# A change to a kernel

A Trainium2 kernel in raw Bass. Each change is traced through the code before it is run; then its result is given, and at the end why.

## The inputs

From the reference program:

~~~python
D_MODEL = 1024
BATCH = 1
SEQ = 512
DEPTH = 4
N_MIXERS = 3
N_MLA_LAYERS = (DEPTH + 2) // 3
N_SWA_LAYERS = (DEPTH + 1) // 3
N_FOX_LAYERS = DEPTH // 3
BLOCK = 128
NEG_INF = -1e30
RMS_EPS = 1e-6
LN_EPS = 1e-5
DEEPNORM_ALPHA = (2 * DEPTH) ** 0.25
DEEPNORM_BETA = (8 * DEPTH) ** -0.25
MLA_HEADS = 16
MLA_NOPE_DIM = 64
MLA_ROPE_DIM = 32
MLA_V_DIM = 64
MLA_Q_RANK = 384
MLA_KV_RANK = 256
ROPE_THETA = 10000.0
MLA_WIDTH = MLA_HEADS * MLA_V_DIM
MLA_IN = MLA_Q_RANK + MLA_KV_RANK + MLA_ROPE_DIM + MLA_WIDTH
SWA_Q_HEADS = 16
SWA_KV_HEADS = 4
SWA_GROUP = SWA_Q_HEADS // SWA_KV_HEADS
SWA_HEAD_DIM = 64
WINDOW = 128
SWA_WIDTH = SWA_Q_HEADS * SWA_HEAD_DIM
SWA_KV_WIDTH = SWA_KV_HEADS * SWA_HEAD_DIM
SWA_IN = 2 * SWA_WIDTH + 2 * SWA_KV_WIDTH
FOX_HEADS = 16
FOX_HEAD_DIM = 64
FOX_WIDTH = FOX_HEADS * FOX_HEAD_DIM
FOX_IN = 4 * FOX_WIDTH + FOX_HEADS
DEPTH_2 = 1
HEAD_DIM = 64
MIX_WIDTH = D_MODEL
GROUP_WIDTH = MIX_WIDTH // 4
CONV_WIDTH = 3
IDX_HEADS = 8
def setup_inputs(seed=0):
    out = dict(first_inputs(seed))
    for name, value in second_inputs(seed + 1).items():
        if name != "x":
            out[name + "_2"] = value
    return out
def setup_inputs(seed=0):
    import zlib
    import numpy as np
    out = dict(_drawn_inputs(seed))
    spreads = {}
    factors = {'mla_q_norm': 8.0, 'mla_kv_norm': 8.0, 'swa_sinks': 7.72, 'g_ple_2': 23.548}
    for name, (base, spread) in spreads.items():
        noise = np.random.default_rng([zlib.crc32(name.encode()), seed]).standard_normal(out[name].shape)
        drawn = base * np.exp(spread * noise) if base else spread * noise
        out[name] = jnp.asarray(drawn.astype(out[name].dtype))
    for name, factor in factors.items():
        out[name] = (out[name] * factor).astype(out[name].dtype)
    return out
~~~

## The kernel

This version passes the check below. Parts that the changes do not touch are left out, as marked.

~~~python
from contextlib import ExitStack
import numpy as np
import concourse.bass as bass
from concourse import mybir
F32 = mybir.dt.float32
F32R = mybir.dt.float32r
I32 = mybir.dt.int32
ALU = mybir.AluOpType
ACT = mybir.ActivationFunctionType
P = 128
S = 512
T = S // P
D = 1024
# ... lines 14 to 21 left out
HEADS = 16
# ... lines 23 to 31 left out
TOPK = min(256, S // 4)
# ... lines 33 to 37 left out
RING = 4
RAW = 3
LEAD = 3
UNIT = 1024
CAUSAL_KEYS = [128, 256, 384, 512]
WINDOW_KEYS = [128, 256, 256, 256]
VF_PARTS = [(0, 3), (3, 6), (6, 8)]
FOX_VALUES = {-1: 1, 2: 2, 5: 3}
OUT_ORDER = (0, 1, 2, 3, 6, 7, 4, 5)
# ... lines 47 to 52 stand in the diff
    units = []
    def tile(name, src, c0, n=P):
        units.append((name, KD, n, [(None, 0, n, reads(src, c0, c0 + n))], 0))
    def values(src, c0):
        for half in range(2):
            units.append(("v", KD // 2, 256, [(None, 0, 256, reads(src[half * 512:(half + 1) * 512, :], c0, c0 + 256))], 0))
# ... lines 59 to 61 left out
    def mla(j):
# ... lines 63 to 71 left out
        def rope(g):
            units.append(("q_rope", QR // P, P, [(None, ROPE * n, ROPE, reads(wq, (4 * g + h) * QH + HD, (4 * g + h + 1) * QH))
                                                 for n, h in enumerate((0, 2, 1, 3))], 0))
# ... lines 75 to 156 left out
    for lo, hi in ((0, KF_A), (KF_A, KF)):
# ... lines 158 to 162 left out
    rows("ple_proj", w["w_ple_proj_2"][0], 2)
    return units
def build(nc, w, consts, out):
    units = plan_units(w)
    ctx = ExitStack()
    with ctx:
        def sb(name, shape, dt=F32):
            return ctx.enter_context(nc.sbuf_tensor(name, shape, dt))
        def sem(name):
            return ctx.enter_context(nc.semaphore(name))
        XTh, XTl = sb("XTh", [P, KD, S], F32R), sb("XTl", [P, KD, S], F32R)
        OTh, OTl = sb("OTh", [P, KD, S], F32R), sb("OTl", [P, KD, S], F32R)
        QKh, QKl = sb("QKh", [P, 8, S], F32R), sb("QKl", [P, 8, S], F32R)
        AB = sb("AB", [P, 8192])
        x_tok = AB[:, 0:T * D].rearrange("p (t n) -> p t n", t=T)
        V = sb("V", [P, T, 256])
        VV = [V, sb("V_odd", [P, T, 256])]
        G = sb("G", [P, 8, S])
        PB = AB[:, T * D:8192]
        misc = sb("misc", [P, 1152])
        w_raw = sb("w_raw", [P, RAW, UNIT])
        w_hi, w_lo = sb("w_hi", [P, RING, UNIT], F32R), sb("w_lo", [P, RING, UNIT], F32R)
        ident = sb("ident", [P, P])
        swap_halves = sb("swap_halves", [P, P])
        zmask = sb("zmask", [P, S])
        ones = sb("ones", [P, P])
        otmp = sb("otmp", [P, S])
        mx, nb, rs, es, ri = (sb(n, [P, 2, 8]) for n in ("mx", "nb", "rs", "es", "ri"))
        sink, nsink = sb("sink", [P, HEADS]), sb("nsink", [P, HEADS])
# ... lines 192 to 207 left out
        banks = ctx.enter_context(nc.psum_tensor("banks", [P, 8, S], F32))
        bank = [banks[:, i, :] for i in range(8)]
# ... lines 210 to 217 left out
        YT = PB[:, 2048:3072]
        HT = [YT, PB[:, 3072:4096]]
        SBP = [[AB[:, 2560 + 2560 * b + 1280 * x:2560 + 2560 * b + 1280 * (x + 1)] for x in range(2)] for b in range(2)]
        PTP = [AB[:, 1280 * x:1280 * (x + 1)] for x in range(2)]
        raw_in = [sem(f"raw_in{i}") for i in range(RAW)]
        fixed = sem("fixed")
        hi_done = sem("hi_done")
        lo_done = sem("lo_done")
# ... lines 226 to 237 left out
        y_done = sem("y_done")
# ... lines 239 to 244 left out
        xt_hi, xt_lo = sem("xt_hi"), sem("xt_lo")
        x_in = [sem(f"x_in{t}") for t in range(T)]
        cst, pool_cst = sem("cst"), sem("pool_cst")
        vec_in = [sem(f"vec_in{i}") for i in range(6)]
        rope_in = [sem(f"rope_in{j}") for j in range(2)]
# ... lines 250 to 258 stand in the diff
        sq_done = sem("sq_done")
        c_tmp, c_hi, c_lo = sem("c_tmp"), sem("c_hi"), sem("c_lo")
        kr_done = sem("kr_done")
        rope_done = sem("rope_done")
        pool_s1 = sem("pool_s1")
        fx, fx_m, fz_done = sem("fx"), sem("fx_m"), sem("fz_done")
        idx_s, idx_r, idx_f = sem("idx_s"), sem("idx_r"), sem("idx_f")
        pool_r, pool_d = sem("pool_r"), sem("pool_d")
        ple_sg = sem("ple_sg")
# ... lines 268 to 273 left out
        fin = sem("fin")
        out_done = sem("out_done")
# ... lines 276 to 295 left out
        slot_at, raw_at, fix_at, n_fix = [0] * RAW, [], [], 0
        for u, unit in enumerate(units):
            slot_at[u % RAW] += 16 * len(unit[3])
            raw_at.append(slot_at[u % RAW])
            n_fix += 2 * unit[4]
            fix_at.append(n_fix)
        def view(t, u, ring):
            _, nk, ncol, _, _ = units[u]
            return t[:, u % ring, 0:nk * ncol].rearrange("p (k n) -> p k n", k=nk)
# ... lines 305 to 308 left out
        class Head:
            def __init__(self, q, k, rows, vb, v, keys, scale, bias, dst, gate=None, sink=None, sel=False, packed=0):
                self.q, self.k, self.rows, self.vb, self.v, self.keys, self.scale = q, k, rows, VV[vb], v, keys, scale
                self.bias, self.dst, self.gate, self.sink, self.sel, self.p0 = bias, dst, gate, sink, sel, packed
# ... lines 313 to 320 left out
        class Pair:
# ... lines 322 to 337 left out
            def s_col(self, t):
                ts = next(ts for ts in self.s_chunks if t in ts)
                return sum(self.keys[u] for u in ts[:ts.index(t)])
# ... lines 341 to 344 left out
        def causal(h):
            return lambda t: zmask[:, S - CAUSAL_KEYS[t]:S]
        def mla_pairs():
            return [Pair(3 + i % 2, i % 3, i // 2 % 2, [(i % 2 * 2 + x) * HD for x in range(2)], CAUSAL_KEYS, MLA_SCALE,
                         lambda t, x: zmask[:, S - CAUSAL_KEYS[t]:S], (OTh, OTl, MLA_OUT[i]), gate=i,
                         rope=(QKl if i % 2 else QKh)[:, 5 + i // 2 % 2, :]) for i in range(HEADS // 2)]
# ... lines 351 to 354 left out
        def fox_pairs():
            return [Pair(i % 3, 3 + i % 3, i // 2 % 2, [(i % 2 * 2 + x) * HD for x in range(2)], CAUSAL_KEYS, SCALE,
                         lambda t, x: zmask[:, S - CAUSAL_KEYS[t]:S], (OTh, OTl, i), gate=i,
                         aug=(QKl if i // 2 % 2 else QKh, ROPE * (i % 2), i // 2)) for i in range(HEADS // 2)]
        def rel_pairs():
            return [Pair(p, 4 + p, 1 - p // 2, [(p % 2 * 2 + x) * HD for x in range(2)], CAUSAL_KEYS, SCALE,
                         lambda t, x, p=p: G[:, (2 * p + x + 4) % 8, S - CAUSAL_KEYS[t]:S],
# ... lines 362 to 364 left out
        RELU = [PB[:, S * i:S * i + S] for i in range(4)]
        IW = PB[HD:HD + IDX_HEADS, 0:S]
# ... lines 367 to 373 left out
        COS, SIN = misc[:, 0:S], misc[:, S:2 * S]
        RA, RB = AB[:, 7680:8192], G[:, 7, :]
        SQ = [PB[:, S * i:S * (i + 1)] for i in range(5)]
        DV = [AB[:, 6656:7168], AB[:, 7168:7680]]
        SG = [PB[:, 0:512], PB[:, 512:1024]]
        Y3 = V[:, :, :].rearrange("p a b -> p (a b)")
# ... lines 380 to 387 stand in the diff
        @block.tensor
        def _(pe):
            c = Count()
            def three(o, ah, al, bh, bl, first, last):
                nc.tensor.matmul(o, ah, bh, start=first, stop=False, skip_group_check=True)
                nc.tensor.matmul(o, ah, bl, start=False, stop=False, skip_group_check=True)
                return nc.tensor.matmul(o, al, bh, start=False, stop=last, skip_group_check=True)
            def unit(name):
                assert units[c.u][0] == name, (name, units[c.u][0])
                pe.wait_ge(lo_done, c.u + 1)
                h, l = view(w_hi, c.u, RING), view(w_lo, c.u, RING)
                c.u += 1
                return h, l
            def begin(n=0):
                g = c.g + n
                if g in place:
                    return bank[place[g]]
                if g >= 2:
                    pe.wait_ge(bank_free[g % 2], g // 2)
                return bank[PROJ + g % 2]
# ... lines 408 to 417 left out
            def columns(part, lo, hi, first, last):
                h, l, o, n0 = part
                nk, m = h.shape[1], h.shape[2]
                for k in range(nk):
                    mm = three(o[0:m, lo - n0:hi - n0], h[:, k, :], l[:, k, :], XTh[:, k, lo:hi], XTl[:, k, lo:hi],
# ... lines 423 to 426 left out
            def tile(name, n0=0):
# ... lines 428 to 431 left out
                else:
                    h, l = unit(name)
                    mm = columns((h, l, begin(), n0), n0, S, True, True)
# ... lines 435 to 437 left out
            def open_half(name, n0=0):
# ... lines 439 to 441 left out
                h, l = unit(name)
                part = (h, l, begin(n), n0)
                columns(part, 256, S, True, False)
# ... lines 445 to 474 left out
            def values(head=0):
                parts = [unit("v"), unit("v")]
                for half in range(2):
                    o = begin()
                    for t in (2 * half, 2 * half + 1):
                        ts = slice(t * P, (t + 1) * P)
                        for k in range(KD):
                            h, l = parts[k // 4]
                            mm = three(o[:, 256 * (t % 2):256 * (t % 2) + 256], XTh[:, k, ts], XTl[:, k, ts],
# ... lines 484 to 488 left out
            def attention(heads, between=None):
                a0 = c.head
                def scores(i):
                    hd, a = heads[i], a0 + i
                    r = slice(0, hd.rows)
# ... lines 494 to 497 left out
                    for t in (0, 2, 1, 3):
                        if t != 2 and a:
                            pe.wait_ge(s_free, 3 * (a - 1) + S_BANK[t] + 1)
                        ts = slice(t * P, (t + 1) * P)
                        ks = slice((t + 1) * P - hd.keys[t], (t + 1) * P)
                        mm = three(bank[S_BANK[t]][:, S_COL[t]:S_COL[t] + hd.keys[t]],
                                   QKh[r, hd.q, ts], QKl[r, hd.q, ts], QKh[r, hd.k, ks], QKl[r, hd.k, ks], True, True)
# ... lines 505 to 540 left out
            def pair_attention(pairs, fill, ahead):
                a0, n_pairs = c.pair, len(pairs)
                t_first = [c.tch + 2 * len(pairs[0].t_chunks) * i for i in range(n_pairs)]
                def scores(i, ch):
# ... lines 545 to 558 left out
                    for t in pr.s_chunks[ch]:
                        ts, ks, cols = at(t)
# ... lines 561 to 566 left out
                    for t in pr.s_chunks[ch]:
                        ts, ks, cols = at(t)
# ... lines 569 to 653 left out
            def row_step(k, t, src, part, first, last):
                for half in range(2):
                    ah, al = src(k, slice(t * P, (t + 1) * P))
                    hs = slice(half * S, (half + 1) * S)
                    mm = three(bank[2 * t + half][:, :], ah, al, part[0][:, 0, hs], part[1][:, 0, hs], first, last)
                return mm
# ... lines 660 to 674 left out
            def out_rows(name, n, src, first=True, last=True, turned=None, turn_at=None, chunk_at=None, early=None):
# ... lines 676 to 702 left out
                parts = []
# ... lines 704 to 706 left out
                for n_row, t in enumerate(ROWS):
                    for i in range(held):
# ... lines 709 to 713 left out
                        if i == held - 1:
                            mm.then_inc(y_done, 1)
# ... lines 716 to 735 left out
            def of(*tiles):
                return lambda k, ts: (tiles[0][:, k, ts], tiles[1][:, k, ts])
            def mla(j):
# ... lines 739 to 774 left out
                def swapped(g):
                    pe.wait_ge(swap_made, 2)
# ... lines 777 to 790 left out
                def vals(g):
                    h, l = kv[-1]
                    for half in range(2):
                        o = begin()
                        for t in (2 * half, 2 * half + 1):
                            ts = slice(t * P, (t + 1) * P)
# ... lines 797 to 835 left out
            pe.wait_ge(ident_in, 16)
# ... lines 837 to 872 left out
            def value_part(o, t, n):
                ts = slice(t * P, (t + 1) * P)
# ... lines 875 to 902 left out
            def fill(i, pos):
                if i == -2:
                    if pos == 0:
# ... lines 906 to 910 left out
                        for t in range(T):
                            mm = nc.tensor.matmul(o[0:HEADS, t * P:S], FT[:, t, :], TRI[:, 0:S - t * P], start=(t == 0),
# ... lines 913 to 926 left out
            pair_attention(fox_pairs(), fill, lambda k: out_ahead("out", of(OTh, OTl), k))
            out_rows("out", KD, of(OTh, OTl), turned=lambda t: x_tok[:, t, :], turn_at=TURNS["ln"], early=early_ln("c", "c", "c"))
# ... lines 929 to 942 left out
            def idx_block(n):
                t, h0 = 1 + n // 2, n % 2 * 4
                keys = CAUSAL_KEYS[t]
                qs = slice((t - 1) * P, t * P)
# ... lines 947 to 950 left out
                for half in range(2):
                    for p, (qp, kp) in enumerate(((QKh, QKh), (QKh, QKl), (QKl, QKh))):
                        for x in range(2):
                            r = slice(HD * x, HD * x + HD)
                            mm = nc.tensor.matmul(bank[2 * half + x][:, 0:keys], qp[r, h0 // 2 + half, qs], kp[r, 4, 0:keys],
# ... lines 956 to 983 left out
            def src(k, ts):
                return OTh[:, OUT_ORDER[k], ts], OTl[:, OUT_ORDER[k], ts]
# ... lines 986 to 991 left out
            def ple_step(k, t):
                row_step(k, t, of(XTh, XTl), ple[k], k == 0, False)
            def ple_early(turn):
                for k in range(4):
                    ple.append(unit("ple_gate"))
# ... lines 997 to 1003 left out
            for lo, hi in ((0, KF_A), (KF_A, KF)):
# ... lines 1005 to 1008 left out
                out_rows("down", hi - lo, lambda k, ts: (ff_dst[lo + k][0][:, ff_dst[lo + k][2], ts],
                                                         ff_dst[lo + k][1][:, ff_dst[lo + k][2], ts]),
# ... lines 1011 to 1024 left out
            src = of(XTh, XTl)
            for k in range(4):
                gone.append(mid(row_step(k, ROWS[3], src, ple[k], k == 0, False)))
            for k in range(4, KD - 2):
                part = unit("ple_gate")
                for t in range(T):
                    mm = row_step(k, t, src, part, False, False)
# ... lines 1032 to 1049 stand in the diff
                    project(t - 1)
            project(T - 1)
            gone.extend([(y_done, c.tile)] * 4)
        NU = len(gone)
        @block.sync
        def _(sp):
            sp.dma_start(ident[:, :], consts["ident"]).then_inc(ident_in, 16)
            def tokens(t):
                sp.dma_start(x_tok[:, t, :], w["x"][0, t * P:(t + 1) * P, :]).then_inc(x_in[t], 16)
            tokens(ROWS[0])
            tokens(ROWS[1])
            conv0 = next(u for u, x in enumerate(units) if x[0] == "conv")
            def bias_rows(h):
                for q in range(4):
                    src = scratch[h].rearrange("q l -> (q l)")[P - 1 - 32 * q:P - 1 - 32 * q + 32 * (REL_L - 1)]
                    sp.dma_start(G[32 * q:32 * q + 32, h, :], src.rearrange("(q l) -> q l", l=REL_L - 1)[:, 0:S]).then_inc(rel_in, 16)
            for u in range(NU):
                if u >= RAW:
                    sp.wait_ge(lo_done, u - RAW + 1)
# ... lines 1069 to 1071 left out
                for k, c0, n, src in units[u][3]:
                    dst = view(w_raw, u, RAW)
# ... lines 1074 to 1076 left out
                        dst = dst[:, k, c0:c0 + n]
                        if len(src.shape) == 3:
                            dst = dst.rearrange("p (h c) -> p h c", c=HD)
                    sp.dma_start(dst, src).then_inc(raw_in[u % RAW], 16)
                if u == conv0:
                    sp.wait_ge(rel_dma, 16 * 8)
# ... lines 1083 to 1092 stand in the diff
            def split(u):
                if u >= NU:
                    return
                act.wait_ge(raw_in[u % RAW], raw_at[u])
                if units[u][4]:
                    act.wait_ge(fixed, fix_at[u])
                if u >= RING:
                    act.wait_ge(*gone[u - RING])
                nc.scalar.activation(view(w_hi, u, RING), view(w_raw, u, RAW), ACT.Copy).then_inc(hi_done, 1)
            def early():
                split(c.u + LEAD)
                c.early = True
            def advance(n=1):
                for _ in range(n):
                    if not c.early:
                        split(c.u + LEAD)
                    c.early = False
                    c.u += 1
            def vectors(i, *names):
                groups_stored(act, c.g)
                for n, v in enumerate(names):
                    act.dma_start(vec[n], v.partition_broadcast(P)).then_inc(vec_in[i], 16)
            def group():
                act.wait_ge(grp, c.g + 1)
                c.g += 1
                return bank[place.get(c.g - 1, PROJ + (c.g - 1) % 2)]
# ... lines 1119 to 1123 left out
            def pair(slot):
                o = group()
                hi(QKh[0:HD, slot, :], o[0:HD, :])
                hi(QKh[0:HD, slot + 1, :], o[HD:P, :])
            def doubled(slot):
                o = group()
                for n in range(2):
                    for x in range(2):
                        hi(QKh[HD * x:HD * x + HD, slot + n, :], o[HD * n:HD * n + HD, :])
# ... lines 1133 to 1143 left out
            def gate(i):
                o = group()
                nc.scalar.activation(G[:, i, :], o[:, :], ACT.Tanh, scale=0.5).then_inc(g_hi, 1)
# ... lines 1147 to 1151 left out
            def attention(heads, between=None):
                a0 = c.head
                def exps(i):
# ... lines 1155 to 1161 left out
                    if hd.sink is not None:
                        ins = nc.scalar.activation(es[:, b, 0:4], nb[:, b, 0:4], ACT.Exp, bias=sink[:, hd.sink:hd.sink + 1])
                    ins.then_inc(exp_done, 1)
                def turned(i):
# ... lines 1166 to 1168 left out
                    for n, j in enumerate((0, 1, 2)):
                        act.wait_ge(t_done, 3 * a + n + 1)
                        width = hd.pn[j] + (P if j == 1 else 0)
                        nc.scalar.activation(PT[:, hd.pt[j]:hd.pt[j] + width], bank[PT_BANK[j]][:, 0:width], ACT.Copy)\
# ... lines 1173 to 1194 left out
            def pair_attention(pairs, fill):
                a0, n_pairs = c.pair, len(pairs)
                def exps(i, x):
# ... lines 1198 to 1206 left out
                    if pr.sinks is not None:
                        ins = nc.scalar.activation(es[:, b, n0:n0 + 4], nb[:, b, n0:n0 + 4], ACT.Exp,
                                                   bias=sink[:, pr.sinks[x]:pr.sinks[x] + 1])
# ... lines 1210 to 1220 left out
                def turned(i):
# ... lines 1222 to 1224 left out
                    for x in range(2):
                        for js in pr.t_chunks:
                            act.wait_ge(pt_done, c.tch + 1)
                            width = pr.t_width(js)
                            nc.scalar.activation(PTP[x][:, pr.pt[js[0]]:pr.pt[js[0]] + width],
                                                 bank[4 + c.tch % 2][:, 0:width], ACT.Copy).then_inc(pt_free, 1)
# ... lines 1231 to 1270 left out
            def spill(t):
                act.dma_start(x_spill[t], x_tok[:, t, :]).then_inc(x_out, 16)
                c.spill += 1
            def reload(src, *tiles):
                if c.spill:
                    act.wait_ge(x_out, 16 * c.spill)
                for t in tiles:
                    act.dma_start(x_tok[:, t, :], src(t)).then_inc(x_back[t], 16)
            def turned_tile(t, save=False):
                ts = slice(t * P, (t + 1) * P)
                for half in range(2):
                    act.wait_ge(xt_done, c.xt + 1)
                    c.xt += 1
                    nc.scalar.activation(XTh[:, 4 * half:4 * half + 4, ts],
                                         bank[2 * t + half][:, :].rearrange("p (k n) -> p k n", k=4), ACT.Copy)\
                        .then_inc(xt_hi, 1)
                if save:
                    spill(t)
# ... lines 1289 to 1319 left out
            def y_squares(t, last_saved):
                if last_saved and t == T - 1:
                    act.wait_ge(y_sum, 1)
                else:
                    act.wait_ge(y_done, c.tile + 1)
# ... lines 1325 to 1329 left out
            def rms_tail(n, src=None, last_saved=False):
# ... lines 1331 to 1338 left out
                for i in range(T):
                    if i == T - 1:
                        advance(2)
                    if i >= 2:
                        turned_tile(ROWS[i - 2])
# ... lines 1344 to 1346 left out
                advance(LEAD - 2)
                x_squares(ROWS[T - 1])
                turned_tile(ROWS[2])
                early()
                turned_tile(ROWS[3])
            def layer_tail_normed(src, gain):
                advance(KD - LEAD - 1)
# ... lines 1354 to 1356 left out
                act.dma_start(V[:, :, :].rearrange("p a b -> p (a b)"), gain.partition_broadcast(P)).then_inc(gain_in, 16)
# ... lines 1358 to 1362 left out
                turned_tile(ROWS[0], True)
                turned_tile(ROWS[1], True)
                advance(LEAD - 1)
# ... lines 1366 to 1370 left out
                turned_tile(ROWS[2], True)
                turned_tile(ROWS[3], True)
                c.tile += T
            def rope_tables(j):
                for n in range(4):
                    rows = slice(ROPE * n, ROPE * n + ROPE)
                    act.dma_start(COS[rows, :], consts["rope"][0:ROPE, :]).then_inc(rope_in[j], 16)
                    act.dma_start(SIN[rows, :], consts["rope"][ROPE:2 * ROPE, :]).then_inc(rope_in[j], 16)
            def mla(j):
                def latent(i):
# ... lines 1381 to 1383 left out
                    stored(nc.scalar.activation(G[:, 2 + i, :], o[:, :], ACT.Copy))
# ... lines 1385 to 1394 left out
                from_tmp(QKh[0:ROPE, 7, :], RA[0:ROPE, :])
                act.wait_ge(g_hi, c.hi)
                for n in range(1, 4):
                    nc.scalar.activation(QKh[ROPE * n:ROPE * n + ROPE, 7, :], QKh[0:ROPE, 7, :].bitcast(F32), ACT.Copy).then_inc(kr_done, 1)
                def high_latents(lo, hi):
                    for i in range(lo, hi):
                        act.wait_ge(c_tmp, 5 * j + i + 1)
                        nc.scalar.activation(OTh[:, i, :], G[:, 2 + i, :], ACT.Copy).then_inc(c_hi, 1)
# ... lines 1403 to 1407 left out
                def query(p):
                    advance()
                    hi(QKh[:, 3 + p % 2, :], group()[:, :])
# ... lines 1411 to 1413 left out
                def rotated(g):
                    c.g += 1
                    from_tmp(QKh[:, 5 + g % 2, :], RA)
                    hi(QKl[:, 5 + g % 2, :], RA)
                def keys(g):
                    advance()
                    for x in range(2):
                        hi(QKh[:, (2 * g + x) % 3, :], group()[:, :])
# ... lines 1422 to 1453 left out
                groups_stored(act, c.g)
                src = (lambda t: x_spill[t]) if j else (lambda t: w["x"][0, t * P:(t + 1) * P, :])
                reload(src, ROWS[0])
                vectors(3 * j, w["ln_g"][3 * j], w["ln_b"][3 * j])
                if j:
# ... lines 1459 to 1470 stand in the diff
                nc.scalar.activation(dst[:, :, x, :], src[:, :, 1 - x, :], ACT.Copy).then_inc(swap_made, 1)
            act.wait_ge(pool_cst, 2)
            rope_tables(0)
            mla(0)
            act.wait_ge(xt_lo, c.xt)
            act.dma_start(misc[:, 0:256], consts["window"]).then_inc(win_in, 16)
            act.dma_start(REL_1H, consts["onehot"]).then_inc(onehot_in, 16)
            def query_pair(p):
                advance()
                hi(QKh[:, 4 + p % 4, :], group()[:, :])
# ... lines 1481 to 1510 left out
            act.dma_start(TRI, consts["tri"]).then_inc(tri_in, 16)
# ... lines 1512 to 1525 left out
            def aug_rows(g):
                rows = QKl if g % 2 else QKh
# ... lines 1528 to 1530 left out
            def pair_tile(slot):
                advance()
                hi(QKh[:, slot, :], group()[:, :])
# ... lines 1534 to 1573 left out
            for x in range(2):
                hi(QKh[HD * x:HD * x + HD, 4, :], o[0:HD, :])
            def index_query(i):
                advance()
                hi(QKh[:, i, 0:S - P], group()[:, 0:S - P])
            index_query(0)
            index_query(1)
# ... lines 1581 to 1586 stand in the diff
            for i in range(4):
                r = HD * (i % 2)
                act.dma_start(POOL_W[i // 2][r:r + HD, r:r + HD], w["pool_w_2"][0, i]).then_inc(pool_in, 16)
            index_query(3)
            def idx_block(n):
                keys = CAUSAL_KEYS[1 + n // 2]
                for h in range(4):
# ... lines 1594 to 1598 left out
                    nc.scalar.activation(RELU[h][:, 0:keys], bank[h][:, 0:keys], ACT.Relu).then_inc(idx_r, 1)
            def pair_tile(slot):
                advance()
                hi(QKh[:, slot, :], group()[:, :])
# ... lines 1603 to 1640 left out
            for lo, hi_m in ((0, KF_A), (KF_A, KF)):
# ... lines 1642 to 1648 left out
                if lo == 0:
                    advance(hi_m)
                    act.wait_ge(w_mid, mark["y3"])
                    for half in range(2):
                        nc.scalar.activation(Y3[:, half * S:half * S + S], bank[6 + half][:, :], ACT.Copy).then_inc(y3, 1)
            vectors(5, w["g_ffn_post_2"][0], w["g_ple_2"][0])
            rms_tail(KF - KF_A, last_saved=True)
            for cc in range(2):
                hi(QKh[:, cc, :], group()[:, :])
            advance(KD + 2)
            for t in range(T):
                act.wait_ge(y_done, c.tile + max(1, 2 * t))
                for half in range(2):
                    ins = nc.scalar.activation(G[:, 2 * t + half, :], bank[2 * t + half][:, :], ACT.Sigmoid)
                ins.then_inc(ple_sg, 1)
        @block.vector
        def _(dve):
            c = Count()
            def link(ins):
                ins.then_inc(chain, 1)
                c.own += 1
                dve.wait_ge(chain, c.own)
            def group():
                dve.wait_ge(grp, c.g + 1)
                c.g += 1
                return bank[place.get(c.g - 1, PROJ + (c.g - 1) % 2)]
            def stored(ins):
                ins.then_inc(bank_free[(c.g - 1) % 2], 1)
            def lo(dst, src, h):
                c.hi += 1
                dve.wait_ge(g_hi, c.hi)
                return nc.vector.tensor_tensor(dst, src, h.bitcast(F32), ALU.subtract)
            def pair(slot):
                o = group()
                lo(QKl[0:HD, slot, :], o[0:HD, :], QKh[0:HD, slot, :])
                stored(lo(QKl[0:HD, slot + 1, :], o[HD:P, :], QKh[0:HD, slot + 1, :]))
            def doubled(slot):
                o = group()
                dve.wait_ge(g_hi, c.hi + 4)
                for n in range(2):
                    for x in range(2):
                        ins = lo(QKl[HD * x:HD * x + HD, slot + n, :], o[HD * n:HD * n + HD, :], QKh[HD * x:HD * x + HD, slot + n, :])
# ... lines 1691 to 1695 left out
            def rotate_first(n, shift):
                rows = slice(0, n)
                o = group()
                ins = nc.vector.tensor_tensor(RA[rows, :], o[rows, :], COS[rows, :], ALU.mult)
# ... lines 1700 to 1703 left out
            def rotate_rest(n, shift):
                rows = slice(0, n)
                o = rotated.pop() if shift else group()
                stored(nc.vector.tensor_tensor(RB[rows, :], o[shift:shift + n, :], SIN[shift:shift + n, :], ALU.mult))
                groups_stored(dve, c.g)
                nc.vector.tensor_tensor(RA[rows, :], RA[rows, :], RB[rows, :], ALU.add).then_inc(g_tmp, 1)
# ... lines 1710 to 1895 left out
            def low(t):
                ts = slice(t * P, (t + 1) * P)
                for half in range(2):
                    dve.wait_ge(xt_hi, c.xt + 1)
                    c.xt += 1
                    ks = slice(4 * half, 4 * half + 4)
                    nc.vector.tensor_tensor(XTl[:, ks, ts], bank[2 * t + half][:, :].rearrange("p (k n) -> p k n", k=4),
                                            XTh[:, ks, ts].bitcast(F32), ALU.subtract).then_inc(xt_lo, 1)
# ... lines 1904 to 1906 left out
            def h_norm(n, t, gain):
# ... lines 1908 to 1910 left out
                nc.vector.scalar_tensor_tensor(HT[t % 2], x_tok[:, t, :], r, gain, ALU.mult, ALU.mult).then_inc(src_done, 1)
            def ln_tail(i):
                xt0[0] = c.xt
                def make(n, t):
# ... lines 1915 to 1917 left out
                    dve.wait_ge(y_done, c.tile + 1)
# ... lines 1919 to 1943 left out
                for n in range(T):
                    make(n, ROWS[n])
                    if n:
                        low(ROWS[n - 1])
                low(ROWS[T - 1])
            def rms_tail(n, last_saved=False):
                xt0[0] = c.xt
                def make(i, t):
# ... lines 1952 to 1957 left out
                    if last_saved and t == T - 1:
                        dve.wait_ge(y_done, c.tile)
                        nc.vector.tensor_tensor(y, y, Y3, ALU.add).then_inc(y_sum, 1)
                    r = inverse()
                    link(nc.vector.scalar_tensor_tensor(y, y, r, vec[0], ALU.mult, ALU.mult))
                    nc.vector.tensor_tensor(x_tok[:, t, :], x_tok[:, t, :], y, ALU.add).then_inc(x_new, 1)
                for i in range(T):
                    if i >= 2:
                        low(ROWS[i - 2])
# ... lines 1967 to 1970 left out
                low(ROWS[2])
                low(ROWS[3])
            def mla(j):
                def inverse_root(n, g):
                    groups_stored(dve, g)
                    link(nc.vector.reciprocal(DV[n], DV[n]))
                def scaled(n, lo, hi):
                    for i in range(lo, hi):
                        nc.vector.scalar_tensor_tensor(G[:, 2 + i, :], G[:, 2 + i, :], qg[:, j, i:i + 1], DV[n],
                                                       ALU.mult, ALU.mult).then_inc(c_tmp, 1)
                def low_latent(i):
                    dve.wait_ge(c_hi, 5 * j + i + 1)
                    nc.vector.tensor_tensor(OTl[:, i, :], G[:, 2 + i, :], OTh[:, i, :].bitcast(F32), ALU.subtract).then_inc(c_lo, 1)
# ... lines 1984 to 1991 left out
                lo(QKl[0:ROPE, 7, :], RA[0:ROPE, :], QKh[0:ROPE, 7, :]).then_inc(kr_done, 1)
                dve.wait_ge(kr_done, 7 * j + 4)
                for n in range(1, 4):
                    nc.vector.tensor_copy(QKl[ROPE * n:ROPE * n + ROPE, 7, :], QKl[0:ROPE, 7, :].bitcast(F32)).then_inc(kr_done, 1)
# ... lines 1996 to 2007 left out
                def query(p):
                    o = group()
                    stored(lo(QKl[:, 3 + p % 2, :], o[:, :], QKh[:, 3 + p % 2, :]))
                def rope(g):
                    o = group()
                    nc.vector.tensor_tensor(RA, o[:, :], COS, ALU.mult)
# ... lines 2014 to 2019 left out
                def low_rope(g, p):
                    rows = (QKl if p else QKh)[:, 5 + g % 2, :]
                    dve.wait_ge(g_hi, hi_rope[g] + p)
                    for x in range(2):
                        r = HD * x + ROPE * p
                        o = HD * x + ROPE * (1 - p)
                        ins = nc.vector.tensor_tensor(rows[o:o + ROPE, :], RA[r:r + ROPE, :], rows[r:r + ROPE, :].bitcast(F32), ALU.subtract)
                    ins.then_inc(rope_done, 1)
                def keys(g):
                    for x in range(2):
                        o = group()
                        stored(lo(QKl[:, (2 * g + x) % 3, :], o[:, :], QKh[:, (2 * g + x) % 3, :]))
                def fill(i, pos):
# ... lines 2033 to 2058 left out
                    elif pos == 1 and i < 7:
                        n = 6 if i == 5 else (3, 4, 5, 7)[i // 2]
                        gate(n)
                        gate_at[n] = c.g
                    elif pos == 2 and i < 6 and i % 2 == 0:
# ... lines 2064 to 2072 stand in the diff
            for i in range(2):
                doubled(2 * i)
            def query_pair(p):
                o = group()
                stored(lo(QKl[:, 4 + p % 4, :], o[:, :], QKh[:, 4 + p % 4, :]))
            query_pair(0)
# ... lines 2079 to 2091 left out
            for rows in (QKh, QKl):
# ... lines 2093 to 2096 left out
            for t in range(T):
                ins = nc.vector.tensor_tensor(FZ[:, HEADS * t:HEADS * t + HEADS], FZ[:, HEADS * t:HEADS * t + HEADS], bf[:, :], ALU.add)
            ins.then_inc(fz_done, 1)
            dve.wait_ge(own, 3)
            for y in range(2):
                z, soft = (v.rearrange("p (q y x) -> p q y x", y=2, x=2)[:, :, y, :] for v in (FZ, FA))
                swapped = FT[:, :, :].rearrange("p t (g x y) -> p (t g) x y", x=2, y=2)[:, :, :, y]
                ins = nc.vector.scalar_tensor_tensor(swapped, z, 0.0, soft, ALU.min, ALU.subtract)
            ins.then_inc(fx, 1)
            def pair_tile(slot):
                o = group()
                stored(lo(QKl[:, slot, :], o[:, :], QKh[:, slot, :]))
            def fill(i, pos):
                if i == -2:
                    if pos == 0:
# ... lines 2112 to 2116 left out
                        for ch, sc in ((7, 1.0 / SCALE), (6, -1.0 / SCALE)):
                            ins = nc.vector.scalar_tensor_tensor(OTl[0:HEADS, ch, :], o[0:HEADS, :], sc,
                                                                 OTh[0:HEADS, ch, :].bitcast(F32), ALU.mult, ALU.subtract)
# ... lines 2120 to 2139 left out
            lo(QKl[0:HD, 4, :], o[0:HD, :], QKh[0:HD, 4, :])
            stored(lo(QKl[HD:P, 4, :], o[0:HD, :], QKh[HD:P, 4, :]))
            for i in range(4):
                o = group()
                stored(lo(QKl[:, i, 0:S - P], o[:, 0:S - P], QKh[:, i, 0:S - P]))
# ... lines 2145 to 2147 left out
            def idx_block(n):
                t, h0 = 1 + n // 2, n % 2 * 4
                for h in range(4):
# ... lines 2151 to 2153 left out
                    if h0 + h == 0:
                        ins = nc.vector.tensor_scalar(WORK[t], r, weight, None, ALU.mult)
                    else:
                        dve.wait_ge(idx_f, 4 * n + h)
                        ins = nc.vector.scalar_tensor_tensor(WORK[t], r, weight, WORK[t], ALU.mult, ALU.add)
                    ins.then_inc(idx_f, 1)
                if h0:
                    dve.wait_ge(idx_f, 4 * n + 4)
                    link(nc.vector.scalar_tensor_tensor(WORK[t], WORK[t], IDX_SCALE, zmask[:, S - CAUSAL_KEYS[t]:S],
                                                        ALU.mult, ALU.add))
            rounds = [t for t in range(1, T) for _ in range(TOPK // 8)]
            def top(n):
                for _ in range(min(n, len(rounds))):
                    t = rounds.pop(0)
                    link(nc.vector.max(top8[:, :], WORK[t]))
                    link(nc.vector.match_replace(WORK[t], top8[:, :], WORK[t], TAKEN))
            nc.vector.memset(CONV_H[:, 0:2], 0.0)
            for cc in range(2):
# ... lines 2172 to 2179 left out
                stored(nc.vector.tensor_tensor(CONV_H[:, 2:514], o[:, :], CONV_A, ALU.mult))
                groups_stored(dve, c.g)
                link(nc.vector.tensor_scalar(CONV_Y, CONV_H[:, 0:512], conv_w[:, cc, 0:1], None, ALU.mult))
                for tap in (1, 2):
                    link(nc.vector.scalar_tensor_tensor(CONV_Y, CONV_H[:, tap:tap + 512], conv_w[:, cc, tap:tap + 1], CONV_Y,
                                                        ALU.mult, ALU.add))
# ... lines 2186 to 2189 left out
                stored(nc.vector.tensor_tensor(otmp[:, :], o[:, :], CONV_Y, ALU.mult))
# ... lines 2191 to 2195 left out
            def pooled(cc):
                o = group()
                groups_stored(dve, c.g - 1)
                stored(nc.vector.tensor_scalar(otmp[:, :], o[:, :], pool_s[:, cc:cc + 1], None, ALU.mult))
# ... lines 2200 to 2202 left out
            def pair_tile(slot):
                o = group()
                stored(lo(QKl[:, slot, :], o[:, :], QKh[:, slot, :]))
# ... lines 2206 to 2218 left out
            def fill(i, pos):
                if pos == 3 and i == -2:
                    top(1)
                elif pos == 3 and i == -1:
                    top(48)
                    link(nc.vector.tensor_scalar(misc[:, :], misc[:, :], TAKEN / 2, NEG, ALU.is_gt, ALU.mult))
# ... lines 2225 to 2235 left out
            for lo_m, hi_m in ((0, KF_A), (KF_A, KF)):
                for m in range(lo_m, hi_m):
# ... lines 2238 to 2240 left out
                    h, l, ch = ff_dst[m]
                    nc.vector.tensor_tensor(otmp[:, :], o[:, :], SG[m % 2], ALU.mult).then_inc(g_tmp, 1)
                    stored(lo(l[:, ch, :], otmp[:, :], h[:, ch, :]))
            dve.wait_ge(y3, 2)
            rms_tail(5, last_saved=True)
# ... lines 2246 to 2261 stand in the diff
                pool.dma_start(dst, src).then_inc(cst, 16)
            pool.memset(eps[:, 0:1], RMS_EPS)
            pool.memset(eps[:, 1:2], LN_EPS)
            pool.memset(ones[:, :], 1.0).then_inc(pool_cst, 1)
            pool.wait_ge(pool_cst, 1)
            pool.memset(rel_t[BUCKETS:BUCKETS + 1, :], 1.0).then_inc(pool_cst, 1)
            def fix(u):
                if u < NU and units[u][4]:
                    _, nk, ncol, _, _ = units[u]
                    pool.wait_ge(raw_in[u % RAW], raw_at[u])
                    v = w_raw[:, u % RAW, 0:nk * ncol].rearrange("p (k n) -> p k n", k=nk)
                    src = v[:, :, 0:ncol // 2].rearrange("p k (h c) -> p k h c", c=ROPE)
                    dst = v[:, :, ncol // 2:ncol].rearrange("p k (h c) -> p k h c", c=ROPE)
                    pool.tensor_copy(dst[:, :, :, 0:16], src[:, :, :, 16:32]).then_inc(fixed, 1)
                    pool.tensor_copy(dst[:, :, :, 16:32], src[:, :, :, 0:16]).then_inc(fixed, 1)
            pool0, pool1 = (u for u, x in enumerate(units) if x[0] == "pool")
            def window_sums(cc):
# ... lines 2279 to 2282 left out
                def link(ins):
                    ins.then_inc(pool_s1, 1)
                    done[0] += 1
                    pool.wait_ge(pool_s1, done[0])
                def doubled(dst, src, by):
                    link(pool.tensor_tensor(dst[:, 16:528], src[:, 16:528], src[:, 16 - by:528 - by], ALU.add))
# ... lines 2289 to 2292 left out
                    doubled(b2, b1, 8)
                for b, rows in ((b1, slice(0, HD)), (b2, slice(HD, P))):
                    link(pool.tensor_tensor(b[rows, 16:528], b[rows, 16:528], V2[rows, cc, :], ALU.mult))
                    ins = pool.tensor_tensor(v0[rows, 16:528], b[rows, 16:528], v0[rows, 16:528], ALU.subtract)
                    if b is b1:
                        link(ins)
# ... lines 2299 to 2306 stand in the diff
                                   ALU.subtract).then_inc(lo_done, 1)
                if u == pool0 + 3:
                    window_sums(0)
                elif u == pool1 + 3:
                    window_sums(1)
_INS = ["x", "ln_g", "ln_b", "mla_w_in", "mla_q_norm", "mla_w_q_up", "mla_kv_norm", "mla_w_kv_up", "mla_w_out",
        "swa_w_in", "swa_sinks", "swa_w_out", "fox_w_in", "fox_b_f", "fox_w_out", "p_2", "rel_bias_2", "g_mix_pre_2",
        "w_in_2", "conv_w_2", "pool_w_2", "pool_scale_2", "w_out_2", "g_mix_post_2", "g_ffn_pre_2", "w_gate_up_2",
        "w_down_2", "g_ffn_post_2", "g_ple_2", "w_ple_gate_2", "w_ple_proj_2"]
def tables():
    f = np.float32
    q, k = np.arange(P)[:, None], np.arange(P)[None, :]
    zmask = np.zeros((P, S), f)
    zmask[:, S - P:] = np.where(k <= q, f(0), f(NEG))
    tri = np.ones((P, S), f)
    tri[:, 0:P] = (k >= q).astype(f)
    inv = f(10000.0) ** (-np.arange(0, ROPE, 2, dtype=f) / f(ROPE))
    ang = (np.arange(S, dtype=f)[:, None] * inv[None, :]).T.astype(f)
# ... lines 2325 to 2328 left out
    counts = np.zeros((P, 2, S), f)
    for i, n in enumerate((2, 4, 8, 16)):
        counts[HD * (i % 2):HD * (i % 2) + HD, i // 2, :] = f(1) / np.minimum(np.arange(S) + 1, n).astype(f)
    d = S - 1 - np.arange(REL_L)
# ... lines 2333 to 2338 left out
    return {"ident": np.eye(P, dtype=f), "zmask": zmask, "tri": tri, "rope": rope, "window": window, "counts": counts,
            "onehot": onehot}
def kernel(**inputs):
    cols = {n: np.asarray(inputs[n]) for n in ("mla_q_norm", "mla_kv_norm", "fox_b_f", "pool_scale_2", "rel_bias_2", "conv_w_2")}
    inputs = dict(inputs)
    inputs["mla_q_norm"] = cols["mla_q_norm"].reshape(2, 3, P).transpose(2, 0, 1)
    inputs["mla_kv_norm"] = cols["mla_kv_norm"].reshape(2, 2, P).transpose(2, 0, 1)
    inputs["fox_b_f"] = cols["fox_b_f"].reshape(HEADS, 1)
    inputs["pool_scale_2"] = cols["pool_scale_2"].reshape(2, P).T
    inputs["rel_bias_2"] = cols["rel_bias_2"].T
    inputs["conv_w_2"] = cols["conv_w_2"].reshape(3, 2, P).transpose(2, 1, 0)
# ... lines 2350 to 2352 left out
    arrays, w, consts = {}, {}, {}
    for group, names in ((w, {n: inputs[n] for n in _INS}), (consts, tables())):
# ... lines 2355 to 2358 left out
    out = nc.dram_tensor("out_dram", (1, S, D), F32, kind="ExternalOutput").ap()
    build(nc, w, consts, out)
    r = _run(nc, [arrays], core_ids=[0])
    return r.results[0]["out_dram"]
~~~

## The check

Each version is built for the chip and then run in the instruction-level simulator with its race detector on. The run must end, and the outputs must be finite and agree with the reference within bounds. A version can fail by a data race, a semaphore race, a deadlock, NaN or inf, wrong values, a read of memory that it has not written, or a refusal by the build. The simulator fills memory that was never written with NaN and refuses most reads of bytes that still belong to an earlier tile.

## Change 1, to the kernel above

~~~diff
--- before.py
+++ after.py
@@ -47,6 +47,8 @@
 ROWS = (3, 2, 1, 0)
 TURNS = {"ln": {(1, 3): 0, (2, 3): 1, (3, 3): 2}, "rms": {(2, 2): 0, (3, 1): 1}, "ln_rms": {(3, 1): 0, (3, 2): 1}}
 MLA_OUT = [5, 6, 7, 3, 4, 0, 1, 2]
+LAST_PIECES = [(0, 512), (512, 768), (768, 1024)]
+LAST_BANKS = [6, 7, 0]
 def reads(src, c0, c1):
     return src[:, c0:c1].rearrange("(k p) n -> p k n", p=P)
 def plan_units(w):
@@ -250,9 +252,9 @@
         win_in, tri_in, pool_in, p_in, rel_in, onehot_in, rel_dma = (
             sem(n) for n in ("win_in", "tri_in", "pool_in", "p_in", "rel_in", "onehot_in", "rel_dma"))
         aug_in = [sem(f"aug_in{p}") for p in range(4)]
-        ident_in = sem("ident_in")
+        ident_in, zmask_in = sem("ident_in"), sem("zmask_in")
+        swap_made = sem("swap_made")
         gain_in = sem("gain_in")
-        swap_made = sem("swap_made")
         ln_var = sem("ln_var")
         own = sem("own")
         chain = sem("chain")
@@ -380,8 +382,7 @@
         V2 = V[:, :, :].rearrange("p (c a) b -> p c (a b)", c=2)
         ff_dst = [(QKh, QKl, m) if m < 8 else (OTh, OTl, m - 8) for m in range(KF_A)]
         ff_dst += [(QKh, QKl, m) for m in range(KF - KF_A)]
-        CONSTANTS = [(zmask[:, :], consts["zmask"]),
-                     (sink[:, :], w["swa_sinks"][0].partition_broadcast(P)),
+        CONSTANTS = [(sink[:, :], w["swa_sinks"][0].partition_broadcast(P)),
                      (bf[:, :], w["fox_b_f"].rearrange("h o -> (h o)").partition_broadcast(P)), (pool_s[:, :], w["pool_scale_2"]), (rel_t[0:BUCKETS, :], w["rel_bias_2"]),
                      (conv_w[:, :, :], w["conv_w_2"]), (qg[:, :, 0:3], w["mla_q_norm"]), (qg[:, :, 3:5], w["mla_kv_norm"])]
         N_CST = 16 * len(CONSTANTS)
@@ -1032,18 +1033,28 @@
                 gone.append(mid(mm))
             parts = []
             def project(t):
+                if t == 0:
+                    parts.extend([unit("ple_proj"), unit("ple_proj")])
                 pe.wait_ge(ple_sg, t + 1)
-                for i in range(2):
-                    mm = row_step(i, t, of(QKh, QKl), parts[2 + i], i == 0, i == 1)
-                mm.then_inc(y_done, 1)
-                c.tile += 1
+                if t < T - 1:
+                    for i in range(2):
+                        mm = row_step(i, t, of(QKh, QKl), parts[2 + i], i == 0, i == 1)
+                    mm.then_inc(y_done, 1)
+                    c.tile += 1
+                    return
+                ts = slice(t * P, (t + 1) * P)
+                pe.wait_ge(fin, 1)
+                for n, (lo, hi) in enumerate(LAST_PIECES):
+                    for i in range(2):
+                        mm = three(bank[LAST_BANKS[n]][:, 0:hi - lo], QKh[:, i, ts], QKl[:, i, ts],
+                                   parts[2 + i][0][:, 0, lo:hi], parts[2 + i][1][:, 0, lo:hi], i == 0, i == 1)
+                    mm.then_inc(y_done, 1)
+                    c.tile += 1
             for t in range(T):
                 for i in range(2):
                     if t == 0:
                         parts.append(unit("ple_gate"))
                     mm = row_step(KD - 2 + i, t, src, parts[i], False, i == 1)
-                if t == 0:
-                    parts += [unit("ple_proj"), unit("ple_proj")]
                 mm.then_inc(y_done, 1)
                 c.tile += 1
                 if t:
@@ -1083,10 +1094,13 @@
                     sp.wait_ge(xt_lo, mark["mixed"])
                 if conv0 <= u < conv0 + 8:
                     bias_rows(u - conv0)
-            for t in range(T):
+            for t in range(T - 1):
                 sp.wait_ge(fin, t + 1)
                 sp.dma_start(out[0, t * P:(t + 1) * P, :], x_tok[:, t, :]).then_inc(out_done, 16)
-            sp.wait_ge(out_done, 16 * T)
+            for n, (lo, hi) in enumerate(LAST_PIECES):
+                sp.wait_ge(fin, T + n)
+                sp.dma_start(out[0, S - P:S, lo:hi], x_tok[:, T - 1, lo:hi]).then_inc(out_done, 16)
+            sp.wait_ge(out_done, 16 * (T - 1 + len(LAST_PIECES)))
         @block.scalar
         def _(act):
             c = Count()
@@ -1459,12 +1473,13 @@
                     layer_tail_normed(src, w["g_mix_pre_2"][0])
                 else:
                     layer_tail(src, save=True)
-            for n, t in enumerate(ROWS):
-                turned_tile(t)
-                if n == 1:
-                    split(0)
-                    split(1)
-            split(2)
+            turned_tile(ROWS[0])
+            turned_tile(ROWS[1])
+            for u in range(LEAD):
+                split(u)
+            act.dma_start(zmask[:, :], consts["zmask"]).then_inc(zmask_in, 16)
+            turned_tile(ROWS[2])
+            turned_tile(ROWS[3])
             act.wait_ge(ident_in, 16)
             for x in range(2):
                 dst, src = (v[:, :].rearrange("p (g s n) -> p g s n", g=4, s=2) for v in (swap_halves, ident))
@@ -1581,6 +1596,7 @@
             index_query(2)
             stored(nc.scalar.activation(iw_t[:, :, :], group()[:, 0:3 * IDX_HEADS].rearrange("p (t h) -> p t h", t=3), ACT.Copy))
             act.dma_start(V2, consts["counts"]).then_inc(pool_in, 16)
+            act.wait_ge(zmask_in, 16)
             nc.scalar.activation(PB[:, 3840:4096], zmask[:, 0:256], ACT.Copy).then_inc(own, 1)
             c.own += 1
             act.wait_ge(own, c.own)
@@ -2064,9 +2080,15 @@
                         query(i + 3)
                 pair_attention(mla_pairs(), fill)
                 ln_tail(3 * j)
-            for t in ROWS:
-                low(t)
+            low(ROWS[0])
+            low(ROWS[1])
+            dve.wait_ge(hi_done, 1)
+            nc.vector.tensor_tensor(view(w_lo, 0, RING), view(w_raw, 0, RAW), view(w_hi, 0, RING).bitcast(F32),
+                                    ALU.subtract).then_inc(lo_done, 1)
+            low(ROWS[2])
+            low(ROWS[3])
             dve.wait_ge(cst, N_CST)
+            dve.wait_ge(zmask_in, 16)
             dve.wait_ge(ident_in, 16)
             nc.vector.tensor_scalar(nsink[:, :], sink[:, :], -1.0, None, ALU.mult)
             mla(0)
@@ -2246,16 +2268,24 @@
             for cc in range(2):
                 o = group()
                 stored(lo(QKl[:, cc, :], o[:, :], QKh[:, cc, :]))
-            for t in range(T):
+            for t in range(T - 1):
                 dve.wait_ge(ple_sg, t + 1)
                 if t:
                     dve.wait_ge(fin, t)
-                dve.wait_ge(y_done, c.tile + min(2 * t + 3, 2 * T))
+                dve.wait_ge(y_done, c.tile + 2 * t + 3)
                 for half in range(2):
                     hs = slice(half * S, half * S + S)
                     ins = nc.vector.tensor_tensor(YT[:, hs], bank[2 * t + half][:, :], G[:, 2 * t + half, :], ALU.mult)
                 link(ins)
                 nc.vector.tensor_tensor(x_tok[:, t, :], x_tok[:, t, :], YT, ALU.add).then_inc(fin, 1)
+            t = T - 1
+            dve.wait_ge(ple_sg, T)
+            dve.wait_ge(fin, T - 1)
+            for n, (lo, hi) in enumerate(LAST_PIECES):
+                dve.wait_ge(y_done, c.tile + 2 * T + n)
+                link(nc.vector.tensor_tensor(YT[:, lo:hi], bank[LAST_BANKS[n]][:, 0:hi - lo],
+                                             G[:, 2 * t + lo // S, lo % S:lo % S + hi - lo], ALU.mult))
+                nc.vector.tensor_tensor(x_tok[:, t, lo:hi], x_tok[:, t, lo:hi], YT[:, lo:hi], ALU.add).then_inc(fin, 1)
         @block.gpsimd
         def _(pool):
             for dst, src in CONSTANTS:
@@ -2299,8 +2329,8 @@
                 ins.then_inc(pool_d, 1)
                 pool.wait_ge(pool_d, cc + 1)
             pool.wait_ge(pool_cst, 2)
-            fix(0)
-            for u in range(NU):
+            pool.wait_ge(lo_done, 1)
+            for u in range(1, NU):
                 fix(u + 1)
                 pool.wait_ge(hi_done, u + 1)
                 pool.tensor_tensor(view(w_lo, u, RING), view(w_raw, u, RAW), view(w_hi, u, RING).bitcast(F32),
~~~

### Trace

1. The hunks, in order.
- H1: adds `LAST_PIECES` (columns 0:512, 512:768, 768:1024) and `LAST_BANKS = [6, 7, 0]`.
- H2: new semaphore `zmask_in`; `swap_made` only moves.
- H3: `zmask` leaves `CONSTANTS`; `N_CST` falls from 128 to 112.
- H4 (PE): `ple_proj` units are fetched in `project(0)`; `project(3)` waits `fin >= 1` and writes banks 6, 7, 0 in three groups, each raising `y_done`.
- H5 (SP): row tile 3 is stored in three DMAs on `fin >= 4, 5, 6`; final wait `out_done >= 96`.
- H6 (ACT): `split(0..2)` all before `turned_tile(ROWS[2])`; `zmask` is loaded from the ACT queue.
- H7 (ACT): `wait_ge(zmask_in, 16)` before its `zmask` copy.
- H8 (DVE): DVE computes `w_lo` slot 0 and raises `lo_done`; waits `zmask_in`.
- H9 (DVE): tail for t = 3 in three pieces.
- H10 (POOL): `fix(0)` removed, waits `lo_done >= 1`, loop starts at u = 1.

2. `y_done` counts. Let Y be `c.tile` on entering the last loop. PE raises: gate0 Y+1, gate1 Y+2, project0 Y+3, gate2 Y+4, project1 Y+5, gate3 Y+6, project2 Y+7, pieces Y+8, Y+9, Y+10. DVE waits `c.tile + 2t + 3` = Y+3, Y+5, Y+7 for t = 0..2 and `c.tile + 2T + n` = Y+8, 9, 10. ACT waits `max(1, 2t)` = Y+1, Y+2, Y+4, Y+6, the four gate groups. Every increment comes from a matmul, and the Trainium skill, "TensorE: Matmul & The Clock Gate", states that matmuls complete in program order, so each count names one group. `gone.extend([(y_done, c.tile)] * 4)` becomes Y+10, but `split` returns for u >= NU, and `gone[u - RING]` with u < NU never reaches the last four entries.

3. Moved `unit("ple_proj")`. `project(0)` runs at t = 1, after both `ple_gate` units were appended at t = 0, so `parts[2]`, `parts[3]` are still the projection units and the unit order is unchanged. The `lo_done` waits come later than before; POOL and ACT do not depend on gate1 being withheld. No cycle arises.

4. Piece 2 writes bank 0, columns 0:256. Is bank 0 still being read? Its last readers are ACT's sigmoid of t = 0 (covered by `ple_sg >= 4`) and DVE's multiply at t = 0, half 0. That multiply precedes `link(ins)`, then the add raises `fin` to 1. `pe.wait_ge(fin, 1)` stands before the pieces and closes it. `fin >= 1` needs only Y+3 and `ple_sg >= 1`, both earlier in PE order, so the wait is reachable.

5. Banks 6 and 7 held gate3; `pe.wait_ge(ple_sg, t + 1)` = 4 follows ACT's sigmoids on both. Concurrent accesses: DVE reads bank 6 (after Y+8) while PE writes 7 or 0; DVE reads 7 while PE writes 0; DVE's t = 1, 2 reads are banks 2 to 5. No two engines share a bank. Each piece opens with `start=True` at i == 0 in its own bank, and widths 512, 256, 256 fit one bank. The moving operand `parts[..][:, 0, lo:hi]` indexes the same [P, 1, 1024] view that `row_step` slices.

6. Gate indices. n = 0: `G[:, 6, 0:512]`. n = 1: lo = 512, `G[:, 7, 0:256]`. n = 2: lo = 768, `768 // 512 = 1`, `768 % 512 = 256`, `G[:, 7, 256:512]`. These match columns 512:768 and 768:1024 of half 1, and bank 0 columns 0:256 hold projection columns 768:1024. One PSUM input per instruction. `YT` reuse: `dve.wait_ge(fin, T - 1)` orders the t = 2 add before piece 0 overwrites `YT[:, 0:512]`; the pieces use disjoint columns, and `link` orders each multiply before its add.

7. `fin` and the stores. Adds raise `fin` to 1, 2, 3, then 4, 5, 6, all from DVE. The Trainium skill, "PSUM — Partial Sum Buffer", gives VectorE a strict FIFO queue and says an increment attached to an instruction fires on its completion. Adds 4, 5, 6 are also separated by the waits in `link`. SP waits `T + n` = 4, 5, 6 and reads only `x_tok[:, 3, lo:hi]`, disjoint from the later adds. Six DMAs give 16 × 6 = 96, waited only in full.

8. `zmask`. The single DMA on `zmask_in` is waited at its full 16. Printed readers are ACT's copy (H7 wait) and DVE's `idx_block` (H8 wait, before `mla(0)`). The attention bias readers are left out; DVE's wait precedes all of its attention code. `N_CST = 16 * len(CONSTANTS)` follows the shorter list: seven DMAs, 112. The DMA sits on ACT behind `split(2)`, so its issue depends on step 10.

9. `lo_done` now has two producers. Can `>= 1` be met by either? POOL's first increment follows `pool.wait_ge(lo_done, 1)`, which only DVE's increment can satisfy, so value 1 is unit 0 and value u+1 is POOL's unit u. DVE's `wait_ge(hi_done, 1)` orders it after ACT's `split(0)`, which itself waited `raw_in[0]` for the DMA into `w_raw` slot 0. SP refills that slot at u = 3 after `lo_done >= 1`; ACT rewrites `w_hi` slot 0 at u = 4 after `gone[0]`. The operand form, F32R output with a bitcast input, is the one `low` uses on DVE, and both SBUF inputs start at partition 0.

10. Removed fixes. The old code ran `fix(0)` and, at u = 0, `fix(1)`. The new loop's first call is `fix(2)`, so `fix(1)` is gone as well. If unit 0 or 1 had flag 1, `act.wait_ge(fixed, fix_at[u])` would never be met. Every printed `units.append` ends in 0, `q_rope` included, and the rotation is served by `swap_halves` in PE's `swapped`. The first units of `mla` are left out. On the printed lines `fix` is a no-op and nothing, waits included, goes with it. At u = 2 a flagged unit would need `lo_done >= 1`, from DVE after `low(ROWS[1])` and `hi_done >= 1`, all ahead of `split(2)` on ACT.

11. Start-up order. ACT: turned 3, turned 2, splits 0 to 2, DMA, turned 1, turned 0. The splits need `raw_in[0..2]`, which SP issues for u < 3 without a `lo_done` wait; where the other two token tiles are loaded is left out. `split(2)` moved ahead of two turned tiles and needs only that DMA. DVE: `low(3)`, `low(2)` need `xt_hi >= 4`, given before `split(0)`; `low(1)`, `low(0)` need `xt_hi` 5 to 8, which wait on PE transposes whose place is left out. POOL waits on DVE's increment, which depends on ACT alone. The chain is acyclic.

12. Weighing. The counts of `y_done`, `fin`, `out_done`, `cst` and `lo_done` agree, and the indices cover all 1024 columns of the last tile. The riskiest new access is PE's write of bank 0 while DVE is still in its tail, closed by `pe.wait_ge(fin, 1)`; next is the shared `lo_done`, closed by `pool.wait_ge(lo_done, 1)`. The dropped `fix(1)` and the attention readers of `zmask` rest on omitted lines, with no printed fault. The version is expected to pass.

Verdict before the run: it passes the check (chance of passing: 85 in 100).

### Result

The version passed the check.

## Why change 1 passed

A near version failed with a data race:

~~~text
PsumBankConflict: PSUM bank conflict (core 0): DVE READ(banks) and the earlier PE WRITE(banks) both use PSUM bank 7, partitions 0-31, and nothing orders them: the earlier instruction is PE instruction #9035 and engine DVE is only synchronized with PE instructions through #9029.
Prior Instruction I-10465 :  PE Matmult out=[dt.float32@banks_set+3840:[[4096, 128], [1, 256]]] in=[dt.float32r@w_hi_set+1792:[[4096, 128], [1, 256]], dt.float32r@QKl_set+896:[[4096, 128], [1, 128]]] start_tensor_calc=False stop_tensor_calc=True tile_size=(128, 128) tile_position=(0, 0)  update:S[y_done]++1
[cut]
~~~

From that version to this one:

~~~diff
--- before.py
+++ after.py
@@ -49,4 +49,5 @@
 MLA_OUT = [5, 6, 7, 3, 4, 0, 1, 2]
 LAST_PIECES = [(0, 512), (512, 768), (768, 1024)]
+LAST_BANKS = [6, 7, 0]
 def reads(src, c0, c1):
     return src[:, c0:c1].rearrange("(k p) n -> p k n", p=P)
@@ -1043,7 +1044,8 @@
                     return
                 ts = slice(t * P, (t + 1) * P)
-                for lo, hi in LAST_PIECES:
+                pe.wait_ge(fin, 1)
+                for n, (lo, hi) in enumerate(LAST_PIECES):
                     for i in range(2):
-                        mm = three(bank[2 * t + lo // S][:, lo % S:lo % S + hi - lo], QKh[:, i, ts], QKl[:, i, ts],
+                        mm = three(bank[LAST_BANKS[n]][:, 0:hi - lo], QKh[:, i, ts], QKl[:, i, ts],
                                    parts[2 + i][0][:, 0, lo:hi], parts[2 + i][1][:, 0, lo:hi], i == 0, i == 1)
                     mm.then_inc(y_done, 1)
@@ -2282,6 +2284,6 @@
             for n, (lo, hi) in enumerate(LAST_PIECES):
                 dve.wait_ge(y_done, c.tile + 2 * T + n)
-                cols = slice(lo % S, lo % S + hi - lo)
-                link(nc.vector.tensor_tensor(YT[:, lo:hi], bank[2 * t + lo // S][:, cols], G[:, 2 * t + lo // S, cols], ALU.mult))
+                link(nc.vector.tensor_tensor(YT[:, lo:hi], bank[LAST_BANKS[n]][:, 0:hi - lo],
+                                             G[:, 2 * t + lo // S, lo % S:lo % S + hi - lo], ALU.mult))
                 nc.vector.tensor_tensor(x_tok[:, t, lo:hi], x_tok[:, t, lo:hi], YT[:, lo:hi], ALU.add).then_inc(fin, 1)
         @block.gpsimd
~~~

The tightest place is the split of the last row tile into pieces, since DVE reads piece n while PE is still writing piece n+1. In the near version the piece went to `bank[2 * t + lo // S]` with t = 3: lo = 0 gives bank 6, while lo = 512 and lo = 768 both give bank 7. DVE's read of piece 1 waits only `c.tile + 2 * T + 1` on `y_done`, so nothing orders it with piece 2's matmuls. The message fits: the write starts at `+3840` = 7 × 512 + 256, width 256, which is piece 2; #9035 − #9029 = 6 matmuls, two calls of `three`. DVE is thus synchronized only through piece 1's last matmul, and its one read of bank 7 before the wait for piece 2 is piece 1's multiply.

The rule comes from the Trainium skill, "PSUM — Partial Sum Buffer": two engines in one bank and quadrant collide even on disjoint columns. Message and page agree.

`LAST_BANKS = [6, 7, 0]` gives each piece its own bank. Bank 0 then needs its old readers finished: `pe.wait_ge(fin, 1)` follows DVE's t = 0 multiply through `link(ins)` and the add, and the `ple_sg` wait follows ACT's sigmoid. Omitting the `fin` wait: not run. The simulator pass settles nothing about the chip.

The trace in hindsight. The forecast was right. Steps 5 and 4 decided it: one bank per piece, and `pe.wait_ge(fin, 1)` before the write to bank 0. The counts hold on recount: Y+1 to Y+10, `fin` 4, 5, 6, 96 and 112. Step 8 rested on left-out attention readers of `zmask`, step 10 on the left-out first units of `mla`, and step 11 on left-out token loads and transposes. Step 10's link between `swap_halves` and `fix` being idle was a guess. The run ended with no race and correct values, which settles for the simulator that dropping `fix(0)` and `fix(1)` leaves no wait unmet and that the `zmask` readers are ordered.

To carry over. When a matmul output is split into pieces that another engine reads one by one while PE is still writing later ones, map each piece to its PSUM bank, because disjoint columns of one bank still collide. For any bank borrowed to avoid that, find the wait that orders its last reader before the new write.
